# Per-layer schedule for the GpSimd S5 phase tables: start block, steps per weight block, and matching spill points on the sync queue

A Trainium2 kernel in raw Bass, reviewed for correctness before it was run.

## The reference

~~~python
import math
import jax, jax.numpy as jnp
from jax import lax
import numpy as np
D_MODEL = 1024
BATCH = 1
SEQ = 512
DEPTH = 2
CHUNK = 64
N_META = 16
EPS = 1e-6
GLA_HEADS = 4
GLA_DK = D_MODEL // 2 // GLA_HEADS
GLA_DV = D_MODEL // GLA_HEADS
GLA_GATE_RANK = 16
GLA_TAU = 16.0
S5_WIDTH = D_MODEL
S5_GROUP = 16
S5_GROUPS = S5_WIDTH // S5_GROUP
S5_STATE = 64
ATT_HEADS = 16
ATT_KV_HEADS = 2
ATT_HEAD_DIM = 64
ATT_GROUP = ATT_HEADS // ATT_KV_HEADS
WINDOW = 128
WINDOW_CHUNKS = WINDOW // CHUNK
BAND = N_META + WINDOW_CHUNKS * CHUNK
REL_BUCKETS = 32
REL_MAX_DIST = 128
N_BRANCH = 3
GLA_QK_W = GLA_HEADS * GLA_DK
GLA_V_W = GLA_HEADS * GLA_DV
ATT_Q_W = ATT_HEADS * ATT_HEAD_DIM
ATT_KV_W = ATT_KV_HEADS * ATT_HEAD_DIM
IN_SIZES = (GLA_QK_W, GLA_QK_W, GLA_V_W, GLA_GATE_RANK, GLA_V_W,
            S5_WIDTH, S5_WIDTH,
            ATT_Q_W, ATT_KV_W, ATT_KV_W, ATT_Q_W,
            N_BRANCH * D_MODEL)
IN_TOTAL = sum(IN_SIZES)
kernel_name = "hybrid_gla_s5_swa_parallel_gated"
def _rmsnorm(x, g):
    xf = x.astype(jnp.float32)
    y = xf * lax.rsqrt(jnp.mean(xf * xf, axis=-1, keepdims=True) + EPS)
    return (y * g.astype(jnp.float32)).astype(x.dtype)
def _split_in(z):
    out, start = [], 0
    for size in IN_SIZES:
        out.append(z[..., start:start + size])
        start += size
    return out
def _t5_bucket(rel):
    half = REL_BUCKETS // 2
    max_exact = half // 2
    ret = jnp.where(rel > 0, half, 0)
    n = jnp.abs(rel)
    nf = jnp.maximum(n, 1).astype(jnp.float32)
    large = max_exact + (jnp.log(nf / max_exact) / math.log(REL_MAX_DIST / max_exact)
                         * (half - max_exact)).astype(jnp.int32)
    large = jnp.minimum(large, half - 1)
    return ret + jnp.where(n < max_exact, n, large)
def _position_tables(rel_table, n_chunks):
    ci = jnp.arange(n_chunks)[:, None]
    pi = jnp.arange(CHUNK)[None, :]
    q_pos = N_META + ci * CHUNK + pi
    k_pos = [jnp.broadcast_to(jnp.arange(N_META)[None, :], (n_chunks, N_META))]
    k_ok = [jnp.ones((n_chunks, N_META), dtype=bool)]
    for off in range(WINDOW_CHUNKS - 1, -1, -1):
        k_pos.append(N_META + (ci - off) * CHUNK + pi)
        k_ok.append(jnp.broadcast_to(ci >= off, (n_chunks, CHUNK)))
    k_pos = jnp.concatenate(k_pos, axis=1)
    valid = jnp.concatenate(k_ok, axis=1)
    mpos = jnp.arange(N_META)
    b_meta = rel_table[_t5_bucket(mpos[None, :] - mpos[:, None])].astype(jnp.float32)
    b_meta = b_meta.transpose(2, 0, 1).reshape(ATT_KV_HEADS, ATT_GROUP, N_META, N_META)
    b_real = rel_table[_t5_bucket(k_pos[:, None, :] - q_pos[:, :, None])].astype(jnp.float32)
    b_real = b_real.transpose(3, 0, 1, 2).reshape(ATT_KV_HEADS, ATT_GROUP, n_chunks, CHUNK, BAND)
    return b_meta, b_real, valid
def _gla_chunk_states(k, v, log_a):
    g = jnp.cumsum(log_a, axis=2)
    g_end = g[:, :, -1:]
    k_t = k * jnp.exp(g_end - g)
    d_state = jnp.einsum('bnchk,bnchv->bnhkv', k_t, v)
    return d_state, jnp.exp(g_end[:, :, 0])
def _gla_mixer(q, k, v, a_lr, w_a2, b_a, norm_g):
    B, L, _ = q.shape
    q = q.reshape(B, L, GLA_HEADS, GLA_DK) * (GLA_DK ** -0.5)
    k = k.reshape(B, L, GLA_HEADS, GLA_DK)
    v = v.reshape(B, L, GLA_HEADS, GLA_DV)
    log_a = (jax.nn.log_sigmoid(a_lr @ w_a2 + b_a) / GLA_TAU).reshape(B, L, GLA_HEADS, GLA_DK)
    def split(t):
        return t[:, :N_META][:, None], t[:, N_META:].reshape((B, -1, CHUNK) + t.shape[2:])
    qm, qr = split(q)
    km, kr = split(k)
    vm, vr = split(v)
    lm, lr = split(log_a)
    ds_m, dec_m = _gla_chunk_states(km, vm, lm)
    ds_r, dec_r = _gla_chunk_states(kr, vr, lr)
    d_state = jnp.concatenate([ds_m, ds_r], axis=1)
    decay = jnp.concatenate([dec_m, dec_r], axis=1)
    def combine(e1, e2):
        a1, s1 = e1
        a2, s2 = e2
        return a1 * a2, a2[..., None] * s1 + s2
    _, state = lax.associative_scan(combine, (decay, d_state), axis=1)
    o_m = jnp.einsum('bnchk,bnhkv->bnchv', qm, state[:, :1]).reshape(B, N_META, GLA_HEADS, GLA_DV)
    o_r = jnp.einsum('bnchk,bnhkv->bnchv', qr, state[:, 1:]).reshape(B, L - N_META, GLA_HEADS, GLA_DV)
    o = _rmsnorm(jnp.concatenate([o_m, o_r], axis=1), norm_g)
    return o.reshape(B, L, GLA_V_W)
def _complex_affine_combine(e1, e2):
    ar1, ai1, br1, bi1 = e1
    ar2, ai2, br2, bi2 = e2
    return (ar2 * ar1 - ai2 * ai1, ar2 * ai1 + ai2 * ar1,
            ar2 * br1 - ai2 * bi1 + br2, ar2 * bi1 + ai2 * br1 + bi2)
def _s5_mixer(u, a_re, a_im, b_re, b_im, c_re, c_im, d_skip, log_dt, w_glu):
    B, L, _ = u.shape
    ug = u.reshape(B, L, S5_GROUPS, S5_GROUP)
    dt = jnp.exp(log_dt)[:, None]
    mag = jnp.exp(a_re * dt)
    ab_re = mag * jnp.cos(a_im * dt)
    ab_im = mag * jnp.sin(a_im * dt)
    den = a_re * a_re + a_im * a_im
    nr, ni = ab_re - 1.0, ab_im
    cf_re = ((nr * a_re + ni * a_im) / den)[..., None]
    cf_im = ((ni * a_re - nr * a_im) / den)[..., None]
    bb_re = cf_re * b_re - cf_im * b_im
    bb_im = cf_re * b_im + cf_im * b_re
    bu_re = jnp.einsum('blgi,gni->blgn', ug, bb_re)
    bu_im = jnp.einsum('blgi,gni->blgn', ug, bb_im)
    shp = (1, L, S5_GROUPS, S5_STATE)
    _, _, x_re, x_im = lax.associative_scan(
        _complex_affine_combine,
        (jnp.broadcast_to(ab_re[None, None], shp), jnp.broadcast_to(ab_im[None, None], shp), bu_re, bu_im),
        axis=1)
    y = jnp.einsum('blgn,gin->blgi', x_re, c_re) - jnp.einsum('blgn,gin->blgi', x_im, c_im)
    y = y.reshape(B, L, S5_WIDTH) + d_skip * u
    y = jax.nn.gelu(y)
    return y * jax.nn.sigmoid(y @ w_glu)
def _band(meta, real):
    n = real.shape[1]
    blocks = [jnp.broadcast_to(meta[:, None], (meta.shape[0], n) + meta.shape[1:])]
    for off in range(WINDOW_CHUNKS - 1, -1, -1):
        pad = jnp.zeros_like(real[:, :off])
        blocks.append(jnp.concatenate([pad, real[:, :n - off]], axis=1))
    return jnp.concatenate(blocks, axis=2)
def _sink_probs(s, sink):
    m = jnp.maximum(jnp.max(s, axis=-1, keepdims=True), sink)
    p = jnp.exp(s - m)
    return p / (jnp.sum(p, axis=-1, keepdims=True) + jnp.exp(sink - m))
def _swa_mixer(q, k, v, sinks, b_meta, b_real, valid):
    B, L, _ = q.shape
    n = (L - N_META) // CHUNK
    q = q.reshape(B, L, ATT_KV_HEADS, ATT_GROUP, ATT_HEAD_DIM) * (ATT_HEAD_DIM ** -0.5)
    k = k.reshape(B, L, ATT_KV_HEADS, ATT_HEAD_DIM)
    v = v.reshape(B, L, ATT_KV_HEADS, ATT_HEAD_DIM)
    sink = sinks.astype(jnp.float32).reshape(ATT_KV_HEADS, ATT_GROUP, 1, 1)
    qm, km, vm = q[:, :N_META], k[:, :N_META], v[:, :N_META]
    s_m = jnp.einsum('bihgd,bjhd->bhgij', qm, km).astype(jnp.float32) + b_meta
    p_m = _sink_probs(s_m, sink).astype(v.dtype)
    o_m = jnp.einsum('bhgij,bjhd->bihgd', p_m, vm).reshape(B, N_META, ATT_Q_W)
    qr = q[:, N_META:].reshape(B, n, CHUNK, ATT_KV_HEADS, ATT_GROUP, ATT_HEAD_DIM)
    keys = _band(km, k[:, N_META:].reshape(B, n, CHUNK, ATT_KV_HEADS, ATT_HEAD_DIM))
    vals = _band(vm, v[:, N_META:].reshape(B, n, CHUNK, ATT_KV_HEADS, ATT_HEAD_DIM))
    s_r = jnp.einsum('bnihgd,bnjhd->bhgnij', qr, keys).astype(jnp.float32) + b_real
    s_r = jnp.where(valid[:, None, :], s_r, -1e30)
    p_r = _sink_probs(s_r, sink[..., None]).astype(v.dtype)
    o_r = jnp.einsum('bhgnij,bnjhd->bnihgd', p_r, vals).reshape(B, L - N_META, ATT_Q_W)
    return jnp.concatenate([o_m, o_r], axis=1)
def setup_inputs(seed: int = 0) -> dict:
    key = jax.random.key(seed)
    ks = jax.random.split(key, 24)
    f = jnp.float32
    nrm = lambda k, shp, s: jax.random.normal(k, shp, f) * s
    G, N = S5_GROUPS, S5_STATE
    x = nrm(ks[0], (BATCH, SEQ, D_MODEL), 1.0)
    meta_tokens = nrm(ks[1], (N_META, D_MODEL), 1.0)
    rel_bias = nrm(ks[2], (REL_BUCKETS, ATT_HEADS), 0.5)
    norm_g = 1.0 + nrm(ks[3], (DEPTH, D_MODEL), 0.01)
    w_in = nrm(ks[4], (DEPTH, D_MODEL, IN_TOTAL), D_MODEL ** -0.5)
    gla_w_a2 = nrm(ks[5], (DEPTH, GLA_GATE_RANK, GLA_QK_W), GLA_GATE_RANK ** -0.5)
    gla_b_a = nrm(ks[6], (DEPTH, GLA_QK_W), 0.1)
    gla_norm_g = 1.0 + nrm(ks[7], (DEPTH, GLA_DV), 0.01)
    s5_a_re = -0.5 + nrm(ks[8], (DEPTH, G, N), 0.01)
    s5_a_im = jnp.pi * jnp.arange(N, dtype=f)[None, None, :] + nrm(ks[9], (DEPTH, G, N), 0.01)
    s5_b_re = nrm(ks[10], (DEPTH, G, N, S5_GROUP), (2.0 * S5_GROUP) ** -0.5)
    s5_b_im = nrm(ks[11], (DEPTH, G, N, S5_GROUP), (2.0 * S5_GROUP) ** -0.5)
    s5_c_re = nrm(ks[12], (DEPTH, G, S5_GROUP, N), N ** -0.5)
    s5_c_im = nrm(ks[13], (DEPTH, G, S5_GROUP, N), N ** -0.5)
    s5_d = nrm(ks[14], (DEPTH, S5_WIDTH), 1.0)
    s5_log_dt = jax.random.uniform(ks[15], (DEPTH, G), f, math.log(1e-3), math.log(1e-1))
    s5_w_glu = nrm(ks[16], (DEPTH, S5_WIDTH, S5_WIDTH), S5_WIDTH ** -0.5)
    attn_sinks = nrm(ks[17], (DEPTH, ATT_HEADS), 0.5)
    w_gla_out = nrm(ks[18], (DEPTH, GLA_V_W, D_MODEL), GLA_V_W ** -0.5)
    w_s5_out = nrm(ks[19], (DEPTH, S5_WIDTH, D_MODEL), S5_WIDTH ** -0.5)
    w_attn_out = nrm(ks[20], (DEPTH, ATT_Q_W, D_MODEL), ATT_Q_W ** -0.5)
    w_out = nrm(ks[21], (DEPTH, D_MODEL, D_MODEL), D_MODEL ** -0.5)
    final_norm_g = 1.0 + nrm(ks[22], (D_MODEL,), 0.01)
    return {"x": x, "meta_tokens": meta_tokens, "rel_bias": rel_bias, "norm_g": norm_g, "w_in": w_in,
            "gla_w_a2": gla_w_a2, "gla_b_a": gla_b_a, "gla_norm_g": gla_norm_g,
            "s5_a_re": s5_a_re, "s5_a_im": s5_a_im, "s5_b_re": s5_b_re, "s5_b_im": s5_b_im,
            "s5_c_re": s5_c_re, "s5_c_im": s5_c_im, "s5_d": s5_d, "s5_log_dt": s5_log_dt,
            "s5_w_glu": s5_w_glu, "attn_sinks": attn_sinks, "w_gla_out": w_gla_out,
            "w_s5_out": w_s5_out, "w_attn_out": w_attn_out, "w_out": w_out,
            "final_norm_g": final_norm_g}
def reference(x, meta_tokens, rel_bias, norm_g, w_in, gla_w_a2, gla_b_a, gla_norm_g,
              s5_a_re, s5_a_im, s5_b_re, s5_b_im, s5_c_re, s5_c_im, s5_d, s5_log_dt, s5_w_glu,
              attn_sinks, w_gla_out, w_s5_out, w_attn_out, w_out, final_norm_g):
    B = x.shape[0]
    meta = jnp.broadcast_to(meta_tokens[None].astype(x.dtype), (B, N_META, D_MODEL))
    h = jnp.concatenate([meta, x], axis=1)
    L = h.shape[1]
    b_meta, b_real, valid = _position_tables(rel_bias, (L - N_META) // CHUNK)
    for layer in range(DEPTH):
        u = _rmsnorm(h, norm_g[layer])
        (gq, gk, gv, ga, g_gate, s_in, s_gate, aq, ak, av, a_gate, m_gate) = _split_in(u @ w_in[layer])
        y_gla = (_gla_mixer(gq, gk, gv, ga, gla_w_a2[layer], gla_b_a[layer], gla_norm_g[layer])
                 * jax.nn.silu(g_gate)) @ w_gla_out[layer]
        y_s5 = (_s5_mixer(s_in, s5_a_re[layer], s5_a_im[layer], s5_b_re[layer], s5_b_im[layer],
                          s5_c_re[layer], s5_c_im[layer], s5_d[layer], s5_log_dt[layer], s5_w_glu[layer])
                * jax.nn.silu(s_gate)) @ w_s5_out[layer]
        y_att = (_swa_mixer(aq, ak, av, attn_sinks[layer], b_meta, b_real, valid)
                 * jax.nn.silu(a_gate)) @ w_attn_out[layer]
        gates = jax.nn.sigmoid(m_gate).reshape(B, L, N_BRANCH, D_MODEL)
        mix = gates[:, :, 0] * y_gla + gates[:, :, 1] * y_s5 + gates[:, :, 2] * y_att
        h = h + mix @ w_out[layer]
    return _rmsnorm(h, final_norm_g)[:, N_META:]
_drawn_inputs = setup_inputs
def setup_inputs(seed=0):
    import zlib
    import numpy as np
    out = dict(_drawn_inputs(seed))
    spreads = {}
    factors = {'norm_g': 5.897,
     'gla_norm_g': 8.0,
     's5_a_re': 64.0,
     's5_a_im': 33.336,
     's5_b_re': 46.248,
     's5_b_im': 46.664,
     's5_c_re': 46.656,
     's5_c_im': 46.472,
     's5_log_dt': 34.072,
     'attn_sinks': 64.0,
     'final_norm_g': 31.868}
    for name, (base, spread) in spreads.items():
        noise = np.random.default_rng([zlib.crc32(name.encode()), seed]).standard_normal(out[name].shape)
        drawn = base * np.exp(spread * noise) if base else spread * noise
        out[name] = __import__('jax').numpy.asarray(drawn.astype(out[name].dtype))
    for name, factor in factors.items():
        out[name] = (out[name] * factor).astype(out[name].dtype)
    return out
~~~

## The kernel before

This version passed the check below.

Parts that the change does not touch are left out, as marked.

~~~python
import math
from contextlib import ExitStack
import numpy as np
import concourse.bass as bass
from concourse import mybir
F32 = mybir.dt.float32
F32R = mybir.dt.float32r
I32 = mybir.dt.int32
ACT = mybir.ActivationFunctionType
ALU = mybir.AluOpType
AX = mybir.AxisListType
P = 128
D_MODEL = 1024
SEQ = 512
DEPTH = 2
CHUNK = 64
N_META = 16
L = N_META + SEQ
HALF = L // 2
EPS = 1e-6
KT = D_MODEL // P
N_CHUNKS = SEQ // CHUNK
GLA_HEADS = 4
GLA_DV = 256
GLA_DK = 128
GLA_RANK = 16
GLA_TAU = 16.0
TOK_TILES = 1 + SEQ // P
SLOTS = 3
ATT_HEADS = 16
HEAD_PAIRS = ATT_HEADS // 2
ATT_DIM = 64
SPAN_A = N_META + CHUNK
BAND = SPAN_A + 2 * CHUNK
ATT_PAIRS = SEQ // P
ATT_UNITS = 1 + 4 * ATT_PAIRS
REL_BUCKETS = 32
REL_MAX_DIST = 128
REL_ZERO = 528
REL_COLS = 600
S5_GROUP = 16
S5_STATE = 64
STRIDE = 4
STEPS = L // STRIDE
PAIRS = 32
QUADS = 4
COL = dict(gq=0, gk=512, gv=1024, ga=2048, gg=2064, sin=3088, sg=4112, aq=5136, ak=6160, av=6288,
           ag=6416, mg0=7440, mg1=8464, mg2=9488)
def _interleave(a, b):
    return [x for j in range(KT) for x in ((a, j), (b, j))]
_MERGE0 = _interleave("mg0", "wgla") + [("sin", j) for j in range(KT)]
ATT_STEPS = ATT_UNITS + 2
ATT_FILL = {c: _MERGE0[2 * c - 2:2 * c] if 1 <= c <= 8 else _MERGE0[c + 7:c + 8] if 9 <= c <= 16 else []
            for c in range(ATT_STEPS)}
S5_FLOATS = 2 * QUADS * P + 2 * QUADS * P + QUADS * P + 2 * QUADS * STEPS
AQ_ORDER = [("aq", (j + 4) % 8) for j in range(8)]
BLOCKS = ([("ga", 0)] + [("gk", j) for j in range(4)] + [("gv", j) for j in range(8)]
          + [("gq", j) for j in range(4)] + [("gg", j) for j in range(8)]
          + AQ_ORDER + [("ak", 0), ("av", 0)] + _MERGE0
          + [("ag", j) for j in range(8)] + _interleave("mg2", "watt")
          + [("glu", j) for j in range(8)]
          + [("sg", j) for j in range(8)] + _interleave("mg1", "ws5")
          + [("wout", j) for j in range(8)])
NB = len(BLOCKS)
AT = {name: i for i, name in enumerate(BLOCKS)}
S5F = [("ag", j) for j in range(8)] + _interleave("mg2", "watt")
S5_IN = 3
S5_OUT = {S5_IN + 3 + 2 * j: j for j in range(KT)}
S5_YT, S5_SPLIT = 21, 22
MATS_0 = [("gk", 3)] + [("gv", j) for j in range(1, 8)] + [("gq", 0)]
MATS_1 = [("sg", 6)] + [("ws5", j) for j in (0, 1, 2, 3, 5)] + [("wout", j) for j in (0, 2, 4)]
MATS_AFTER = {b: (m, k) for m, at in enumerate((MATS_0, MATS_1)) for k, b in enumerate(at)}
SPILL_AT = {BLOCKS[AT_ + 1]: (m, k - 1) for m, at in enumerate((MATS_0, MATS_1)) for k, b in enumerate(at)
            for AT_ in (BLOCKS.index(b),) if k}
LOAD_C_AT = {BLOCKS[AT_ + 1]: (m, ([2] if k == 0 else []) + ([k + 3] if k + 3 < KT else []))
             for m, at in enumerate((MATS_0, MATS_1)) for k, b in enumerate(at) for AT_ in (BLOCKS.index(b),)}
PHASE_FIRST = BLOCKS.index(("gv", 0))
PHASE_BASE = 9
PHASE_SPILL = {BLOCKS[PHASE_FIRST + PHASE_BASE + 2 * j]: j for j in range(KT)}
GATES = ("gg", "ag", "sg")
META_KINDS = ("ga", "gk", "gv", "ak", "av", "sin")
MERGES = ("mg0", "mg2", "mg1")
OUTS = ("wgla", "watt", "ws5")
TANHS = [b for b in BLOCKS if b[0] in GATES + MERGES + ("glu",)]
TANH_AT = {name: i for i, name in enumerate(TANHS)}
NT = len(TANHS)
def mat_sums(m):
    return [(m, x) for k in range(KT + 1)
            for x in ([("mbt", k - 1), ("toep", k - 1)] if k else [("ct", 0)])
            + ([("ct", k + 1)] if k + 1 < KT else [])]
def layer_sums(ly):
    head = [("norm", 0)] + [("gate", h) for h in range(4)]
    last = ly == DEPTH - 1
    tail = ([("ktok", t) for t in range(5)] + [("vtok", t) for t in range(5)]
            + [("ds", 0)] + [("go", 0)] * (not last)
            + [x for n in (1, 3, 5, 7) for x in (("ds", n), ("ds", n + 1), ("go", n), ("go", n + 1))]
            + [("gt", n) for n in range(last, 9)]
            + [("vwin", 0)]
            + [(k, c - late) for c in range(ATT_STEPS) for k, late in (("sc", 0), ("ao", 2), ("pt", 1))
               if last <= c - late < ATT_UNITS]
            + [("vre", 0), ("vim", 0)]
            + [x for j in range(KT) for x in (("y", j),) + ((("vre", j + 1), ("vim", j + 1)) if j + 1 < KT else ())])
    return ([(ly, x) for x in head] + (mat_sums(0) if ly == 0 else []) + [(ly, x) for x in tail]
            + (mat_sums(1) if ly == 0 else []))
AUX = ([(-1, ("xin", i)) for i in range(9)] + [(-1, ("prm", 0)), (-1, ("bias", 0)), (-1, ("s5p", 0))]
       + layer_sums(0) + layer_sums(1) + [(1, ("fin", j)) for j in range(KT)])
AUX_AT = {name: i for i, name in enumerate(AUX)}
def rel_buckets():
    rel = np.arange(REL_COLS) - REL_ZERO
    half = REL_BUCKETS // 2
    exact = half // 2
    n = np.abs(rel)
    nf = np.maximum(n, 1).astype(np.float32)
    large = exact + (np.log(nf / np.float32(exact)).astype(np.float32)
                     / np.float32(math.log(REL_MAX_DIST / exact)) * (half - exact)).astype(np.int32)
    large = np.minimum(large, half - 1)
    bucket = np.where(rel > 0, half, 0) + np.where(n < exact, n, large)
    return (np.arange(REL_BUCKETS)[:, None] == bucket[None, :]).astype(np.float32)
def trunk(nc, x, meta_tokens, rel_bias, norm_g, w_in, gla_w_a2, gla_b_a, gla_norm_g, s5_a_re, s5_a_im,
          s5_b_re, s5_b_im, s5_c_re, s5_c_im, s5_d, s5_log_dt, s5_w_glu, attn_sinks, w_gla_out,
          w_s5_out, w_attn_out, w_out, final_norm_g, rel_onehot, out):
    ctx = ExitStack()
    with ctx:
        top = [(nc.sbuf_base + 31) // 32 * 32]
        def sb(name, shape, dt=F32, at=None):
            size = int(np.prod(shape[1:])) * 4
            size = (size + 31) // 32 * 32
            if at is None:
                at = top[0]
                top[0] += size
# ... lines 131 to 136 left out
        WIDE = KT * L * 4
        o_h = top[0]
        H = sb("residual", [P, KT, L])
        Z4 = sb("s5_steps", [P, KT, QUADS, STEPS], at=[o_h, o_h + WIDE])
        UH = sb("u_hi", [P, KT, L], F32R)
        o_ul = top[0]
        UL = sb("u_lo", [P, KT, L], F32R)
        o_mix = top[0]
        MIX = sb("mix", [P, KT, L])
        o_yh = top[0]
        YH = sb("y_hi", [P, KT, L], F32R)
        XIN = sb("x_tokens", [P, 4, D_MODEL], at=[o_yh, o_yh + WIDE])
        o_yl = top[0]
        YL = sb("y_lo", [P, KT, L], F32R)
        O = sb("o_branch", [P, KT, L], at=[o_yl, o_yl + WIDE])
        MIN = sb("meta_in", [N_META, D_MODEL], at=[o_yl, o_yl + WIDE])
        o_w = top[0]
        WR = sb("w_raw", [P, SLOTS, KT, P])
        WL = sb("w_lo", [P, SLOTS, KT, P], F32R, at=[o_w, o_w + SLOTS * KT * P * 4])
        WH = sb("w_hi", [P, SLOTS, KT, P], F32R)
        ID = sb("identity", [P, P])
        ONES = sb("ones", [P, P])
        EYE32 = sb("eye_by_quadrant", [P, 32])
        r = [o_h, o_h + WIDE]
        BW = sb("bias_window", [P, ATT_HEADS, 3 * CHUNK], at=r)
        BM = sb("bias_meta", [P, ATT_PAIRS, ATT_HEADS, N_META], at=r)
        BMM = sb("bias_meta_meta", [N_META, ATT_HEADS, N_META])
        RESET = sb("chunk_reset", [P, L])
        PRM = sb("params", [P, 52])
        NG = PRM[:, 0:24].rearrange("p (l k) -> p l k", k=KT)
        BA = PRM[:, 24:32].rearrange("p (l h) -> p l h", h=GLA_HEADS)
        GN = PRM[:, 32:36].rearrange("p (l m) -> p l m", m=2)
        SD = PRM[:, 36:52].rearrange("p (l k) -> p l k", k=KT)
        S5P = sb("s5_params", [P, DEPTH, 3, PAIRS])
        r = [o_yl + 4096, o_yl + WIDE]
        PRS = sb("params_rows", [52, P], at=r)
        S5R = sb("s5_rows", [P, P], at=r)
        LDR = sb("s5_dt_rows", [DEPTH * PAIRS, 2], at=r)
        LDB = sb("s5_dt_wide", [DEPTH * PAIRS, 2, S5_STATE], at=r)
        SINK = sb("sinks", [P, DEPTH, ATT_HEADS])
        WA2 = sb("gla_wa2", [GLA_RANK, DEPTH, 512])
        APW = sb("s5_powers", [P, 2, DEPTH, PAIRS, 5])
        AB = sb("s5_a", [P, 3, DEPTH, PAIRS])
        CF = sb("s5_in_factor", [P, 2, DEPTH, PAIRS])
        DEC = sb("gla_chunk_decay", [P, 4, 9])
        r = [o_mix + 4096, o_mix + 8192]
        SP_ = sb("s5_small", [P, 12, DEPTH, PAIRS], at=r)
        IK = sb("s5_int", [P, DEPTH, PAIRS], I32, at=r)
        WARM = sb("act_table", [P, 8])
        o_tmp = top[0]
        TA = sb("tmp_act", [P, 2, L])
        TD = sb("tmp_dve", [P, 2, L])
        base, end = top[0], nc.sbuf_usable_end // 32 * 32
        r = [base, end]
        GQ = sb("gla_q", [P, 4, L], at=r)
        o_gk = r[0]
        GK = sb("gla_k", [P, 4, L], at=r)
        o_gg = r[0]
        GG = sb("gla_decay", [P, 4, L], at=r)
        o_ktok = r[0]
        KTOK = sb("gla_k_tok", [P, TOK_TILES, 512], at=r)
        o_vtok = r[0]
        VTOK = sb("gla_v_tok", [P, TOK_TILES, 1024], at=r)
        ST = sb("gla_state", [P, 2, 4, GLA_DV], at=r)
        ALR = sb("gla_rank", [P, L], at=[o_yh, o_yh + WIDE])
        OT0 = sb("gla_o_tok_meta", [P, 2, GLA_DV], at=[o_yh, o_yh + WIDE])
        OT_B = sb("gla_o_tok_b", [P, 4, 2, GLA_DV], at=[o_gk, o_gg])
        r = [o_gg, o_ktok]
        OT_A = sb("gla_o_tok_a", [P, 4, 2, GLA_DV], at=r)
        OSS = sb("gla_o_squares", [P, 9, 2], at=r)
        OSD = sb("gla_o_std", [P, 9, 2], at=r)
        r = [base, end]
        Z = sb("s5_in", [P, KT, STRIDE, STEPS], at=r)
        o_aq = r[0]
        AQ = sb("att_q", [P, KT, L], at=r)
        o_att = r[0]
        AKD = sb("att_k", [P, 2, L], at=r)
        AV = sb("att_v", [P, L], at=r)
        AVX = sb("att_v_split", [P, ATT_PAIRS - 1, SPAN_A], at=r)
        VA = sb("att_v_a", [SPAN_A, ATT_PAIRS, P], at=r)
        VB = sb("att_v_b", [P, ATT_PAIRS, P], at=r)
        SC = sb("att_scores", [P, 2, 4, BAND], at=r)
        SCM = sb("att_scores_meta", [N_META, ATT_HEADS, N_META], at=r)
        PTA = sb("att_pt_a", [SPAN_A, 4 * P], at=r)
        PTB = sb("att_pt_b", [P, 4 * P], at=r)
        MX = sb("att_max", [P, ATT_HEADS], at=r)
        NMX = sb("att_neg_max", [P, ATT_HEADS], at=r)
        SMM = sb("att_sum", [P, ATT_HEADS], at=r)
        ES = sb("att_sink_term", [P, ATT_HEADS], at=r)
        r = [base, base + WIDE]
        MM = sb("s5_prod", [P, 4, L], at=r)
        RR = sb("s5_rot", [P, 2, QUADS, STEPS], at=r)
        XX = sb("s5_state", [P, 2, QUADS, STEPS], at=r)
        GH = sb("s5_gelu_hi", [P, KT, L], F32R, at=[o_aq, o_aq + WIDE])
        GL = sb("s5_gelu_lo", [P, KT, L], F32R, at=[o_h, o_h + WIDE])
        MSB = sb("s5_loaded", [P, 2, S5_FLOATS], at=[o_att, end])
# ... lines 233 to 247 left out
        MB = [mat_buffers(0, [o_mix + 8192, o_mix + WIDE], [o_vtok, end]),
              mat_buffers(1, [o_aq, o_aq + WIDE], [o_att, end])]
        r = [o_yh + 2112, o_yh + WIDE]
        PB = sb("s5_phase_ones", [P, 2, PAIRS, 12], at=r)
        PS = sb("s5_phase_twelves", [P, 2, PAIRS, 11], at=r)
        PT = sb("s5_phase_tmp", [P, 2, QUADS * STEPS], at=r)
        PHO = sb("s5_phase", [P, 2, QUADS * STEPS], at=r)
# ... lines 255 to 258 left out
        BROW = sb("bias_rows", [ATT_HEADS, REL_COLS], at=[o_mix, o_mix + WIDE])
        MXH = sb("mix_hi", [P, KT, L], F32R, at=[base, end])
        MXL = sb("mix_lo", [P, KT, L], F32R, at=[o_mix, o_mix + WIDE])
        U = sb("u_full", [P, KT, L], at=[o_ul, o_ul + WIDE])
        r = [o_ul - WIDE, o_mix]
        XO = sb("out_tokens", [P, 4, D_MODEL], at=r)
        r[0] = o_ul
        FG = sb("final_scale", [P, D_MODEL], at=r)
        FSQ = sb("out_squares", [P, 2, 4, P], at=r)
        FSS = sb("out_sums", [P, 4, KT], at=r)
        FV = sb("out_var", [P, 2, 4], at=r)
        RING = ctx.enter_context(nc.psum_tensor("ring", [P, 4, 512], F32))
        AX_ = ctx.enter_context(nc.psum_tensor("aux", [P, 4, 512], F32))
        MATD = nc.dram_tensor("s5_matrices", [DEPTH, KT, P, S5_FLOATS], F32).ap()
        FD = nc.dram_tensor("bias_skew", [CHUNK, ATT_HEADS, REL_COLS], F32).ap()
        def sem(name):
            return ctx.enter_context(nc.semaphore(name))
# ... lines 276 to 356 left out
        W_DRAM = dict(wgla=w_gla_out, watt=w_attn_out, ws5=w_s5_out, glu=s5_w_glu, wout=w_out)
        HD = nc.dram_tensor("residual_spill", [P, KT, L], F32).ap()
# ... lines 359 to 362 left out
        def _(sp):
# ... lines 364 to 382 left out
            def load_block(n):
                ly, b = divmod(n, NB)
                kind, j = BLOCKS[b]
                if n >= SLOTS:
                    sp.wait_ge(block_done, n - SLOTS + 1)
# ... lines 388 to 411 left out
            def spill_mats(m, j):
# ... lines 413 to 421 left out
                for p in range(STRIDE):
                    sp.dma_start(mat_part(d, "toep")[32 * p:32 * p + 32].rearrange("i (q x) -> q i x", q=QUADS),
                                 MB[m]["toep"][:, 32 * p:32 * p + P]).then_inc(mats_spilled[j % 2], 16)
            def spill_phase(ly, j):
                sp.wait_ge(phase_ready, 8 * ly + j + 1)
                sp.dma_start(mat_part(MATD[ly, j], "phase"), PHO[:].rearrange("p r x -> p (r x)")
                             ).then_inc(phase_spilled, 16)
            const(SINK[:], attn_sinks.rearrange("(o l) h -> o l h", o=1).broadcast_to([P, DEPTH, ATT_HEADS]))
            load_b(0)
            load_c(0, 0)
            load_c(0, 1)
            sp.wait_ge(bias_rows_sb, 1)
            sp.dma_start(FD.rearrange("i h r -> h i r"),
                         BROW[:].unsqueeze(1).broadcast_to([ATT_HEADS, CHUNK, REL_COLS])).then_inc(
                bias_rows_out, 16)
            def bias_view(start, n_rows, n_keys):
                return bass.AP(FD.tensor, start,
                               [[ATT_HEADS * REL_COLS - 1, n_rows], [REL_COLS, ATT_HEADS], [1, n_keys]])
            def load_bias(ly):
                if ly == 0:
                    sp.wait_ge(bias_rows_out, 16)
                    sp.dma_start(BMM[:], bias_view(REL_ZERO, N_META, N_META)).then_inc(bias_in, 16)
                sp.wait_ge(h_spilled, 16 * ly + 16)
                for half in range(2):
                    rows = slice(64 * half, 64 * half + 64)
                    sp.dma_start(BW[rows, :, CHUNK * half:CHUNK * half + 2 * CHUNK],
                                 bias_view(REL_ZERO - CHUNK, CHUNK, 2 * CHUNK)).then_inc(bias_in, 16)
                    for p in range(ATT_PAIRS):
                        sp.dma_start(BM[rows, p],
                                     bias_view(REL_ZERO - N_META - P * p - CHUNK * half, CHUNK, N_META)
                                     ).then_inc(bias_in, 16)
            for ly in range(DEPTH):
                for b in range(NB):
                    n = ly * NB + b
                    name = BLOCKS[b]
                    if name == _MERGE0[0]:
                        evacuated(sp, ly, ("ak", 0))
                        sp.dma_start(AKD[64:128, 0, :], AKD[0:64, 0, :]).then_inc(akd_loaded, 16)
                        sp.dma_start(AKD[0:64, 1, :], AKD[64:128, 1, :]).then_inc(akd_loaded, 16)
                    if name == AQ_ORDER[0]:
                        load_bias(ly)
                    if name == ("gk", 0):
                        sp.wait_ge(u_ready, KT * ly + KT)
                        sp.dma_start(HD, H[:]).then_inc(h_spilled, 16)
                    if name in SPILL_AT and ly == 0:
                        spill_mats(*SPILL_AT[name])
                    if name in LOAD_C_AT and ly == 0:
                        for j in LOAD_C_AT[name][1]:
                            load_c(LOAD_C_AT[name][0], j)
                    if name in PHASE_SPILL:
                        spill_phase(ly, PHASE_SPILL[name])
                    if name == ("sg", 0) and ly == 0:
                        aux_result(sp, 0, ("y", 6))
                        aux_result(sp, 0, ("y", 7))
                        load_b(1)
                        load_c(1, 0)
                        load_c(1, 1)
                    if name == ("ag", 0):
                        evacuated(sp, ly, ("sin", 6), ("sin", 7))
                        sp.wait_ge(h_spilled, 16 * ly + 16)
                        sp.wait_ge(smax_ready, unit(ly, ATT_UNITS - 1))
                    if name in (("ag", 0), ("ag", 1)):
                        for q in (2 * name[1], 2 * name[1] + 1):
                            for p in range(STRIDE):
                                sp.dma_start(Z4[32 * p:32 * p + 32, :, q, :],
                                             Z[32 * q:32 * q + 32, :, STRIDE - 1 - p, :]).then_inc(
                                                 steps_loaded, 16)
                    if name == S5F[S5_YT]:
                        aux_read(sp, ly, ("y", 6))
                        aux_read(sp, ly, ("y", 7))
                        for q in range(QUADS):
                            for t in range(STRIDE):
                                sp.dma_start(Z[32 * q:32 * q + 32, :, t, :],
                                             Z4[32 * t:32 * t + 32, :, q, :]).then_inc(yt_loaded, 16)
                    if name == ("sg", 0):
                        sp.wait_ge(yt_loaded, 256 * ly + 256)
                        sp.dma_start(H[:], HD).then_inc(h_back, 16)
                    if name == ("wout", 0) and ly == DEPTH - 1:
                        produced(sp, ly, ("mg1", KT - 1))
                        sp.dma_start(FG[:], final_norm_g.rearrange("(o d) -> o d", o=1).broadcast_to([P, D_MODEL])
                                     ).then_inc(fg_loaded, 16)
                    if n + SLOTS < DEPTH * NB:
                        load_block(n + SLOTS)
            for i in range(2):
                for e in range(2):
                    t = 2 * e + i
                    sp.wait_ge(out_ready[e], i + 1)
                    sp.dma_start(out[0, P * t:P * t + P, :], XO[:, t]).then_inc(out_stored, 16)
            sp.wait_ge(out_stored, 64)
        @block.gpsimd
        def _(pool):
            n_step = [0]
            def link(ins):
                n_step[0] += 1
                ins.then_inc(pool_step, 1)
                pool.wait_ge(pool_step, n_step[0])
            link(pool.memset(ID[:], 0.0))
            pool.memset(ONES[:], 1.0).then_inc(id_ready, 1)
# ... lines 520 to 532 left out
            def phases(ly):
# ... lines 534 to 544 left out
                    link(pool.tensor_tensor(t[1], a[1], b[0], ALU.mult))
                    yield pool.tensor_tensor(o[1], t[0], t[1], ALU.add)
                def powers(buf, n):
                    size = 1
                    while size < n - 1:
                        k = min(size, n - 1 - size)
                        shape = [P, PAIRS, k]
                        for ins in product([buf[:, ri, :, 1 + size:1 + size + k] for ri in range(2)],
                                           [buf[:, ri, :, 1:1 + k] for ri in range(2)],
                                           [buf[:, ri, :, size:size + 1].broadcast_to(shape) for ri in range(2)],
                                           None, shape[1:]):
                            link(ins)
                        size += k
                        yield
                pool.wait_ge(phase_in, 1)
                if ly:
                    produced(pool, ly - 1, ("ws5", KT - 1))
                for buf in (PB, PS):
                    pool.memset(buf[:, 0, :, 0:1], 1.0)
                    link(pool.memset(buf[:, 1, :, 0:1], 0.0))
                for ri in range(2):
                    link(pool.tensor_copy(PB[:, ri, :, 1:2], AB[:, ri, ly].unsqueeze(2)))
                yield from powers(PB, 12)
                for ins in product([PS[:, ri, :, 1:2] for ri in range(2)], [PB[:, ri, :, 11:12] for ri in range(2)],
                                   [PB[:, ri, :, 1:2] for ri in range(2)], None, [PAIRS, 1]):
                    link(ins)
                yield
                yield from powers(PS, 11)
                for j in range(KT):
                    qs = slice(QUADS * j, QUADS * j + QUADS)
                    shape = [P, QUADS, 11, 12]
                    if ly or j:
                        pool.wait_ge(phase_spilled, 16 * (8 * ly + j))
                    for ins in product([PHO[:, ri].rearrange("p (q a b) -> p q a b", a=11, b=12) for ri in range(2)],
                                       [PS[:, ri, qs].unsqueeze(3).broadcast_to(shape) for ri in range(2)],
                                       [PB[:, ri, qs].unsqueeze(2).broadcast_to(shape) for ri in range(2)],
                                       None, shape[1:]):
                        n_step[0] += 1
                        ins.then_inc(pool_step, 1)
                        pool.wait_ge(pool_step, n_step[0])
                        last = ins
                        yield
                    pool.engine_nop().then_inc(phase_ready, 1)
            for ly in range(DEPTH):
                work = phases(ly)
                for b in range(NB):
                    lo_part(ly * NB + b)
                    if b >= PHASE_FIRST:
                        next(work, None)
        @block.tensor
        def _(pe):
            def aux_take(ly, name):
                h, k = aux(ly, name)
                if k:
                    pe.wait_ge(aux_free[h], k)
                return h
            def moving(kind, t, c0, c1):
                if kind == "glu" and c0 == N_META:
                    return t.rearrange("p (s c) -> p s c", s=STRIDE)[:, :, N_META // STRIDE:]
                return t[:, c0:c1]
            def project_as_made(ly, b, xh, xl, made, base):
                t0 = first(ly, b[0])
                n = ly * NB + AT[b]
                r, k = ring(ly, b)
                if k:
                    pe.wait_ge(slot_free[r], k)
                pe.wait_ge(hi_ready, n + 1)
                pe.wait_ge(lo_ready, n + 1)
                for kt in range(KT):
                    pe.wait_ge(made, base + kt + 1)
                    for term, (w, xx) in enumerate(((WH, xh), (WL, xh), (WH, xl))):
                        for hf, c0, c1 in column_parts(t0):
                            last = pe.matmul(RING[:, 2 * r + hf, 0:c1 - c0], w[:, n % SLOTS, kt, :],
                                             moving(b[0], xx[:, kt], c0, c1),
                                             start=(term == 0 and kt == 0),
                                             stop=(term == 2 and kt == KT - 1))
                last.then_inc(block_done, 1)
            def project(ly, b, xh, xl):
                t0 = first(ly, b[0])
                n = ly * NB + AT[b]
                r, k = ring(ly, b)
                if k:
                    pe.wait_ge(slot_free[r], k)
                pe.wait_ge(hi_ready, n + 1)
                for term, (w, xx) in enumerate(((WH, xh), (WH, xl), (WL, xh))):
                    if term == 2:
                        pe.wait_ge(lo_ready, n + 1)
                    for kt in range(KT):
                        for hf, c0, c1 in column_parts(t0):
                            last = pe.matmul(RING[:, 2 * r + hf, 0:c1 - c0], w[:, n % SLOTS, kt, :],
                                             moving(b[0], xx[:, kt], c0, c1),
                                             start=(term == 0 and kt == 0),
                                             stop=(term == 2 and kt == KT - 1))
                last.then_inc(block_done, 1)
            def filler(ly, b):
                if b[0] in OUTS:
                    if b[1] == 0:
                        project_as_made(ly, b, YH, YL, ylo_ready, 32 * ly + 8 * OUTS.index(b[0]))
                    else:
                        project(ly, b, YH, YL)
# ... lines 645 to 725 left out
            for ly in range(DEPTH):
# ... lines 727 to 730 left out
                for hd in range(GLA_HEADS):
# ... lines 732 to 735 left out
                    last.then_inc(aux_full[h], 1)
                for b in BLOCKS[1:17]:
                    project(ly, b, UH, UL)
                    mat_turn(ly, b)
                pe.wait_ge(kdec_ready, 4 * ly + 4)
                for t in range(TOK_TILES):
# ... lines 742 to 745 left out
                    last.then_inc(aux_full[h], 1)
                evacuated(pe, ly, ("gv", 6), ("gv", 7))
                for t in range(TOK_TILES):
                    h = aux_take(ly, ("vtok", t))
# ... lines 750 to 753 left out
                    last.then_inc(aux_full[h], 1)
                evacuated(pe, ly, ("gq", 2), ("gq", 3))
                for t in range(TOK_TILES):
                    aux_read(pe, ly, ("ktok", t))
# ... lines 758 to 959 left out
        def _(act):
# ... lines 961 to 969 left out
            def tanh_consumed(t):
# ... lines 971 to 976 left out
                else:
                    evacuated(act, ly, (OUTS[MERGES.index(kind)], j))
            def y_hi(k, src, j):
                t0 = first(k // 24, "gg")
                act.wait_ge(y_ready, k + 1)
                act.activation(YH[:, j, t0:], src[:, t0:], ACT.Copy).then_inc(yhi_ready, 1)
            def take(ly, b):
# ... lines 984 to 996 left out
                elif kind == "ga":
                    act.activation(two(ALR[0:GLA_RANK]), ps[0:GLA_RANK], ACT.Copy).then_inc(free, 1)
                elif kind == "gq":
                    act.activation(two(GQ[:, j], t0), ps, ACT.Copy, scale=GLA_DK ** -0.5).then_inc(free, 1)
                elif kind == "gk":
                    act.activation(two(GK[:, j]), ps, ACT.Copy).then_inc(free, 1)
                elif kind == "gv":
                    act.activation(two(O[:, j]), ps, ACT.Copy).then_inc(free, 1)
                elif kind == "aq":
# ... lines 1006 to 1065 left out
            for ly in range(DEPTH):
# ... lines 1067 to 1107 left out
                def block_turn(b):
# ... lines 1109 to 1111 left out
                    take(ly, b)
                for b in BLOCKS:
                    kind, j = b
                    if b in _MERGE0 or b in S5F:
                        continue
                    block_turn(b)
                    if kind == "gv" and j % 2 == 0:
                        log_sigmoid(j // 2)
                        if j:
                            decay_to_end(j // 2 - 1)
                    if b == ("gq", 0):
                        decay_to_end(3)
                        act.activation(DEC[:, :, 0:1], GG[:, :, N_META - 1:N_META], ACT.Exp,
# ... lines 1125 to 1137 left out
                    mat_turn(ly, b)
                    if b == ("gq", 3):
                        all_spilled(act, ly)
                        for t in range(TOK_TILES):
# ... lines 1142 to 1245 left out
        def _(dve):
# ... lines 1247 to 1299 left out
            def take(ly, b):
# ... lines 1301 to 1307 left out
                if kind in GATES:
                    g = GATES.index(kind)
                    t = ly * NT + TANH_AT[b]
                    dve.wait_ge(tanh_ready, 24 * ly + 8 * g + j + 1)
# ... lines 1312 to 1341 left out
                else:
                    g = OUTS.index(kind)
                    evacuated(dve, ly, (MERGES[g], j))
                    t = ly * NT + TANH_AT[(MERGES[g], j)]
# ... lines 1346 to 1358 left out
            def gla_gates(ly):
                for hd in range(GLA_HEADS):
                    h = aux_result(dve, ly, ("gate", hd))
                    dve.tensor_scalar(two(GG[:, hd]), halves(aslot(h)), BA[:, ly, hd:hd + 1], None, ALU.add
                                      ).then_inc(aux_free[h], 1)
                dve.wait_ge(reset_ready, 2)
# ... lines 1365 to 1424 left out
            def gla_norm(ly):
                def scaled(n):
                    for hp in range(2):
                        last = dve.tensor_scalar(otok(n)[:, hp], otok(n)[:, hp], OSS[:, n, hp:hp + 1], None, ALU.mult)
                    last.then_inc(otok_ready, 1)
                def scaled_meta():
                    for rows in (slice(0, N_META), slice(64, 64 + N_META)):
                        for hp in range(2):
                            last = dve.tensor_scalar(OT0[rows, hp], OT0[rows, hp], OSS[rows, 0, hp:hp + 1], None,
                                                     ALU.mult)
                    last.then_inc(otok_ready, 1)
# ... lines 1436 to 1467 left out
            def attention(ly):
# ... lines 1469 to 1485 left out
                def softmax(u):
# ... lines 1487 to 1505 left out
                    tt(es, SINK[:, ly, hd], mx, ALU.subtract)
                    dve.tensor_scalar(NMX[:, 0:4], mx, -1.0, None, ALU.mult).then_inc(smax_ready, 1)
                    dve.wait_ge(exp_ready, unit(ly, u))
                    link(tt(sm, sm, es, ALU.add))
# ... lines 1510 to 1524 left out
            def exponential(o, x, k, r, q):
                link(dve.tensor_scalar(x, x, -87.0, 88.0, ALU.max, ALU.min))
                link(dve.tensor_scalar(k, x, 1.4426950408889634, 12582912.0, ALU.mult, ALU.add))
                link(dve.tensor_scalar(k, k, 12582912.0, None, ALU.subtract))
                link(dve.scalar_tensor_tensor(r, k, -0.693359375, x, ALU.mult, ALU.add))
                link(dve.scalar_tensor_tensor(r, k, 2.12194440e-4, r, ALU.mult, ALU.add))
                link(dve.tensor_scalar(q, r, 1.0 / 5040, None, ALU.mult))
                for f in (720, 120, 24, 6, 2, 1):
                    link(dve.scalar_tensor_tensor(q, q, 1.0 / f, r, ALU.add, ALU.mult))
                link(dve.tensor_scalar(IK[:], k, 127.0, None, ALU.add))
                link(dve.tensor_scalar(IK[:], IK[:], 23, None, ALU.logical_shift_left))
                link(dve.scalar_tensor_tensor(o, q, 1.0, IK[:].bitcast(F32), ALU.add, ALU.mult))
            def double_angle(s, c, t):
# ... lines 1538 to 1547 left out
            def s5_prepare():
# ... lines 1549 to 1555 left out
                link(dve.tensor_scalar(k, phi, 1.0 / (2 * math.pi), 12582912.0, ALU.mult, ALU.add))
                link(dve.tensor_scalar(k, k, 12582912.0, None, ALU.subtract))
                c1 = 6.28125
                c2 = float(np.float32(2 * math.pi - c1).view(np.uint32) & np.uint32(0xFFFFF000))
# ... lines 1560 to 1564 left out
                link(dve.scalar_tensor_tensor(r, k, -c3, r, ALU.mult, ALU.add))
                link(dve.tensor_scalar(r, r, 0.25, None, ALU.mult))
                yield
                link(tt(t2, r, r, ALU.mult))
                link(dve.tensor_scalar(s, t2, 1.0 / 362880, None, ALU.mult))
                for f in (-5040.0, 120.0, -6.0):
                    link(dve.scalar_tensor_tensor(s, s, 1.0 / f, t2, ALU.add, ALU.mult))
                link(dve.scalar_tensor_tensor(s, s, 1.0, r, ALU.add, ALU.mult))
                link(dve.tensor_scalar(c, t2, -1.0 / 3628800, None, ALU.mult))
                for f in (40320.0, -720.0, 24.0, -2.0):
                    link(dve.scalar_tensor_tensor(c, c, 1.0 / f, t2, ALU.add, ALU.mult))
                link(dve.tensor_scalar(c, c, 1.0, None, ALU.add))
                yield
                double_angle(s, c, t1)
# ... lines 1579 to 1592 left out
                dve.reciprocal(den, den)
                link(dve.tensor_scalar(nr, pw(0, 1), 1.0, None, ALU.subtract))
                tt(t1, nr, are, ALU.mult)
                link(tt(t2, pw(1, 1), aim, ALU.mult))
# ... lines 1597 to 1614 left out
            def input_matrix(m):
                dve.wait_ge(s5_par, 32 * m + 32)
                BB, BT, SB_ = MB[m]["bb"], MB[m]["bt"], MB[m]["b"]
# ... lines 1618 to 1625 left out
            def s5_matrices(m, j):
                if j >= 2:
                    spilled(dve, m, j - 2)
                MM, CAM, CT = MB[m]["prod"], MB[m]["cam"][:, j % 2], MB[m]["ct"][j % 2]
                BB, MBM = MB[m]["bb"], MB[m]["mbm"]
# ... lines 1631 to 1657 left out
                products(BB[:, :, qs], 4, MBM[:, 0], MBM[:, 1], False)
                link(dve.tensor_scalar(MB[m]["dsk"][:], EYE32[:], SD[:, m, j:j + 1], None, ALU.mult))
                dve.engine_nop().then_inc(mats_ready, 1)
            def s5_scan(ly, j):
# ... lines 1662 to 1706 left out
            aux_read(dve, -1, ("s5p", 0))
            next(prepare)
            next(prepare)
            for ly in range(DEPTH):
                inverse_rms(ly, ("norm", 0))
# ... lines 1712 to 1727 left out
                gla_norm(ly)
                for b in BLOCKS:
                    kind, j = b
                    if b in _MERGE0 or kind == "gg" or (b in S5F and b != ("ag", 0)):
# ... lines 1732 to 1771 left out
            for t in (0, 1):
                dve.tensor_scalar(XO[:, t], XO[:, t], FV[:, 0, t:t + 1], None, ALU.mult).then_inc(out_ready[0], 1)
_INS = ["x", "meta_tokens", "rel_bias", "norm_g", "w_in", "gla_w_a2", "gla_b_a", "gla_norm_g", "s5_a_re",
        "s5_a_im", "s5_b_re", "s5_b_im", "s5_c_re", "s5_c_im", "s5_d", "s5_log_dt", "s5_w_glu",
        "attn_sinks", "w_gla_out", "w_s5_out", "w_attn_out", "w_out", "final_norm_g"]
def kernel(**inputs):
# ... lines 1778 to 1781 left out
    for name in _INS:
        a = np.ascontiguousarray(inputs[name])
        arrays[f"in_{name}"] = a
        args.append(nc.dram_tensor(f"in_{name}", a.shape, mybir.dt.from_np(a.dtype), kind="ExternalInput").ap())
    a = rel_buckets()
    arrays["rel_onehot"] = a
    args.append(nc.dram_tensor("rel_onehot", a.shape, F32, kind="ExternalInput").ap())
    args.append(nc.dram_tensor("out_0", (1, SEQ, D_MODEL), F32, kind="ExternalOutput").ap())
# ... lines 1790 to 1793 left out
~~~

## The change

The S5 phase tables are built on GpSimd in small steps between the `lo_part` calls of the weight blocks, and the sync queue spills each finished table to DRAM. The change makes that schedule depend on the layer. Layer 0 starts later, at `("gq", 0)`, and takes two generator steps per block, which keeps GpSimd free during the early blocks. Layer 1 keeps the old start and pace. `PHASE_SPILL` becomes one dictionary per layer so that the sync queue picks up each table at the new block.

~~~diff
--- before.py
+++ after.py
@@ -73,11 +73,12 @@
 SPILL_AT = {BLOCKS[AT_ + 1]: (m, k - 1) for m, at in enumerate((MATS_0, MATS_1)) for k, b in enumerate(at)
             for AT_ in (BLOCKS.index(b),) if k}
 LOAD_C_AT = {BLOCKS[AT_ + 1]: (m, ([2] if k == 0 else []) + ([k + 3] if k + 3 < KT else []))
              for m, at in enumerate((MATS_0, MATS_1)) for k, b in enumerate(at) for AT_ in (BLOCKS.index(b),)}
-PHASE_FIRST = BLOCKS.index(("gv", 0))
-PHASE_BASE = 9
-PHASE_SPILL = {BLOCKS[PHASE_FIRST + PHASE_BASE + 2 * j]: j for j in range(KT)}
+PHASE_FIRST = (BLOCKS.index(("gq", 0)), BLOCKS.index(("gv", 0)))
+PHASE_STEPS = (2, 1)
+PHASE_BASE = (7, 9)
+PHASE_SPILL = [{BLOCKS[PHASE_FIRST[ly] + PHASE_BASE[ly] + (2 * j) // PHASE_STEPS[ly]]: j for j in range(KT)} for ly in range(DEPTH)]
 GATES = ("gg", "ag", "sg")
 META_KINDS = ("ga", "gk", "gv", "ak", "av", "sin")
 MERGES = ("mg0", "mg2", "mg1")
 OUTS = ("wgla", "watt", "ws5")
@@ -467,10 +468,10 @@
                         spill_mats(*SPILL_AT[name])
                     if name in LOAD_C_AT and ly == 0:
                         for j in LOAD_C_AT[name][1]:
                             load_c(LOAD_C_AT[name][0], j)
-                    if name in PHASE_SPILL:
-                        spill_phase(ly, PHASE_SPILL[name])
+                    if name in PHASE_SPILL[ly]:
+                        spill_phase(ly, PHASE_SPILL[ly][name])
                     if name == ("sg", 0) and ly == 0:
                         aux_result(sp, 0, ("y", 6))
                         aux_result(sp, 0, ("y", 7))
                         load_b(1)
@@ -588,10 +589,11 @@
             for ly in range(DEPTH):
                 work = phases(ly)
                 for b in range(NB):
                     lo_part(ly * NB + b)
-                    if b >= PHASE_FIRST:
-                        next(work, None)
+                    if b >= PHASE_FIRST[ly]:
+                        for _ in range(PHASE_STEPS[ly]):
+                            next(work, None)
         @block.tensor
         def _(pe):
             def aux_take(ly, name):
                 h, k = aux(ly, name)
~~~

## The check

The check is the build for the chip, then a run in the instruction-level simulator with its race detector on. The run must end, and the outputs must be finite and agree with the reference within bounds. The ways it can end:

A. it passes
B. a data race: two accesses to the same memory (SBUF, PSUM or DRAM) that nothing orders, a PSUM bank conflict among them
C. a semaphore race: a wait that different increments can meet, or an increment or clear that is not ordered with a wait and can change what the wait sees
D. deadlock or hang: instructions wait on each other for ever, whether the build finds the cycle, the simulator stops, or the run times out
E. NaN or inf turns up in an output or on the way
F. wrong values: finite, but they differ from the reference by more than the check allows
G. a read of memory that was never written or still holds another tile's data, or an access out of bounds
H. the build refuses the kernel: no space, an operand or instruction that the hardware rules do not allow, or a check of the builder such as low-precision accumulation
I. the chip stops the program with an error

## The review, before the run

**What moves.** Only the interleaving of `next(work, None)` with `lo_part` on GpSimd, and the place of `spill_phase` on the sync queue. Arithmetic, shapes, dtypes and buffers are unchanged, so the risk lies in the waits that tie the two queues together.

**Block indices.** ga is 0, gk 1–4, gv 5–12, gq 13–16, gg 17–24 and aq starts at 25. Layer 0 therefore has `PHASE_FIRST` 13 and spills table j at index 13+7+j = 20+j. Layer 1 spills at 14+2j, as before.

**Generator steps.** `powers(PB, 12)` runs with size 1, 2, 4, 8 and gives four yields. The product into `PS` gives one. `powers(PS, 11)` gives four. That is nine setup yields.

Each j then yields once per instruction that `product` yields. Part of `product` is not shown, but two per table is the only count that lets the earlier, passing schedule run. One per table would have stalled that schedule at j=3, and three would have made the sync queue wait for a block not yet loaded.

So `phase_ready` for table j is incremented inside `next` number 12+2j. The same call then enters table j+1 and meets `pool.wait_ge(phase_spilled, 16 * (8 * ly + j))`.

**The two-sided constraint.** Let GpSimd signal and then block at block p, and let the sync queue spill at block s.
- GpSimd must reach p. Before iteration s the sync queue has loaded blocks up to s+2, so p ≤ s+2.
- The sync queue must reach s. Iteration s−1 ends in `load_block(s+2)`, whose `sp.wait_ge(block_done, n - SLOTS + 1)` needs block_done ≥ s, so block s−1 must be finished on TensorE. `project` waits `pe.wait_ge(lo_ready, n + 1)`, so `lo_part(s-1)` must have run. GpSimd is stopped after `lo_part(p)`, so s ≤ p+1.

**Old schedule, and layer 1 now.** p = 16+2j and s = 14+2j, so s = p−2. This is the lower edge and is legal.

**New layer 0.** Block 13+i makes calls 2i+1 and 2i+2. Call 12 is the second call at i=5, so p = 18. The spill is at s = 20 = p+2, one beyond the limit.

Traced for j=0:
- GpSimd finishes `lo_part(18)`, makes call 11 and then call 12. It increments `phase_ready` to 1 and waits for `phase_spilled` ≥ 16.
- The only increment of `phase_spilled` is in `spill_phase`, at the top of sync iteration 20.
- Sync iteration 19 first issues `load_block(22)`, which waits for block_done ≥ 20, so block 19 (`("gg", 2)`) must be done.
- Block 19 on TensorE needs lo_ready ≥ 20. That is `lo_part(19)`, queued on GpSimd behind the blocked wait.

GpSimd waits for sync, sync for TensorE and TensorE for GpSimd. No other shown code increments `phase_spilled` or could supply `lo_part(19)`. With this pace a layer-0 base of 3 to 6 satisfies both limits for every j; 7 does not.

**Checked and found safe.**
- `PHASE_SPILL` keys: eight distinct names per layer, 20–27 for layer 0.
- `phase_ready` counts: `8 * ly + j + 1` still matches one nop per table. The generator has ample calls left to finish.
- `PHO` reuse: the `phase_spilled` wait still guards the next table's writes against the spill DMA. That correct guard is also the link that closes the cycle.
- `PB`, `PS`, `PT` over the YH region: layer 0 starts later than before, so earlier users of the region have more time. `ALR` and `OT0` end within the first 2112 bytes, below these buffers.
- Semaphore increments: no new increments or waits, only a new order.
- Numerics and builder rules: the same instructions and operands as before.

**Least trust.** The pair `PHASE_BASE = (7, 9)` and `PHASE_STEPS = (2, 1)`, in its layer-0 entry. The remaining doubt is the unseen body of `lo_part`: if `lo_ready` were advanced by another engine, the cycle would break.

Chances: A 4%, B 2%, C 1%, D 91%, E 0.5%, F 0.5%, G 0.5%, H 0.5%, I 0%.

Forecast: D

## The result

The version deadlocked.

~~~text
DeadlockException: Deadlock detected!
simulate(): machine quiescent with 40 timeline(s) still parked — deadlock:
  core 0 I-1218: parked on SemWait { wait: SyncWait { sync_type: semaphore, id: 172, ant_name: Some("phase_spilled"), wait_mode: sem_ge_imm, wait_value: Some(16), wait_reg: None }, receive_overhead_ns: 35 }
  core 0 I-1219: parked on DeviceAcquire { device: Engine { engine: Pool, component: WAIT_STAGE }, role: OTHER, parts: DeviceParts { mask: 65535, mode: 0 } }
  core 0 I-1221: parked on DeviceAcquire { device: Engine { engine: Pool, component: WAIT_STAGE }, role: OTHER, parts: DeviceParts { mask: 65535, mode: 0 } }
  core 0 I-1223: parked on DeviceAcquire { device: Engine { engine: Pool, component: WAIT_STAGE }, role: OTHER, parts: DeviceParts { mask: 65535, mode: 0 } }
  core 0 I-14796: parked on SemWait { wait: SyncWait { sync_type: semaphore, id: 105, ant_name: Some("block_done"), wait_mode: sem_ge_imm, wait_value: Some(20), wait_reg: None }, receive_overhead_ns: 4 }
  core 0 I-17172: parked on SemWait { wait: SyncWait { sync_type: semaphore, id: 105, ant_name: Some("block_done"), wait_mode: sem_ge_imm, wait_value: Some(20), wait_reg: None }, receive_overhead_ns: 11 }
  core 0 I-336: parked on SemWait { wait: SyncWait { sync_type: semaphore, id: 105, ant_name: Some("block_done"), wait_mode: sem_ge_imm, wait_value: Some(20), wait_reg: None }, receive_overhead_ns: 0 }
  core 0 I-3382: parked on DeviceAcquire { device: Engine { engine: PE, component: WAIT_STAGE }, role: OTHER, parts: DeviceParts { mask: 65535, mode: 0 } }
  core 0 I-3382: parked on SemWait { wait: SyncWait { sync_type: semaphore, id: 104, ant_name: Some("lo_ready"), wait_mode: sem_ge_imm, wait_value: Some(20), wait_reg: None }, receive_overhead_ns: 29 }
  core 0 I-3383: parked on DeviceAcquire { device: Engine { engine: PE, component: WAIT_STAGE }, role: OTHER, parts: DeviceParts { mask: 65535, mode: 0 } }
  core 0 I-3384: parked on DeviceAcquire { device: Engine { engine: PE, component: WAIT_STAGE }, role: OTHER, parts: DeviceParts { mask: 65535, mode: 0 } }
  core 0 I-3385: parked on DeviceAcquire { device: Engine { engine: PE, component: WAIT_STAGE }, role: OTHER, parts: DeviceParts { mask: 65535, mode: 0 } }
  core 0 I-3386: parked on DeviceAcquire { device: Engine { engine: PE, component: WAIT_STAGE }, role: OTHER, parts: DeviceParts { mask: 65535, mode: 0 } }
  core 0 I-3387: parked on DeviceAcquire { device: Engine { engine: PE, component: WAIT_STAGE }, role: OTHER, parts: DeviceParts { mask: 65535, mode: 0 } }
[cut]
~~~

## Why

**The fault** is the layer-0 entry of `PHASE_BASE = (7, 9)` taken with the layer-0 pace in `PHASE_STEPS = (2, 1)`. Together they place the layer-0 `spill_phase` of tables 0 to 6 one block too late on the sync queue; after table 7 the layer-0 generator ends without a further wait.

**Code order on each queue, layer 0, table j = 0:**
- GpSimd: `lo_part(18)`, then two `next(work, None)` calls. The second increments `phase_ready` and goes on into table 1, where it meets `pool.wait_ge(phase_spilled, 16 * (8 * ly + j))`, value 16. `lo_part(19)` comes after that wait.
- Sync: iteration 19 ends in `load_block(22)`, whose `sp.wait_ge(block_done, n - SLOTS + 1)` asks for 20. The spill of table 0, the shown source of `phase_spilled`, opens iteration 20.
- TensorE: for block 19 it executes `pe.wait_ge(lo_ready, n + 1)`, value 20. Only after that block does `block_done` become 20.

So GpSimd waits for a spill that sync has not reached. Sync waits for block 19 to finish, and TensorE waits for `lo_part(19)`, which is queued behind GpSimd's own wait.

**The arithmetic.** Setup yields nine times and each table twice. The signal for table j falls in call 12+2j, which at two calls per block from block 13 is block p = 18+j. The spill stands at s = 13+7+j = 20+j. Sync can reach s only if block s−1 is done, so s ≤ p+1. GpSimd can reach p only if it is loaded, so p ≤ s+2. Here s = p+2.

**The message agrees, value by value.** It shows a wait for `phase_spilled` to reach 16, one for `lo_ready` to reach 20 and three for `block_done` to reach 20. A TensorE wait for `lo_ready` 20 means that blocks 0 to 18 were past that point and block 19 was not, which places GpSimd's stop after `lo_part(18)`. I-3382 is listed both with the `lo_ready` wait and on PE's `WAIT_STAGE`; the other instructions parked on Pool's and PE's `WAIT_STAGE` have numbers just after I-1218 and I-3382 and fit work queued behind these waits.

**Why the version before passed.** There p = 16+2j and s = 14+2j, so both limits held. Layer 1 keeps that schedule.

**Repair.** No repair is shown. The smallest is the layer-0 base alone, for example `PHASE_BASE = (6, 9)`, which gives s = 19+j = p+1. By the same arithmetic any value from 3 to 6 meets both limits for every j, and 5 (s = p) leaves a block of slack above. This would remove the cycle itself, since the spill then precedes the load that needs the blocked `lo_part`. Not run.

The list of dictionaries, the two lookups `PHASE_SPILL[ly]` and the layer-0 start at `("gq", 0)` need no change under that repair.

**Not settled.** The two yields per table are inferred from the earlier schedule that passed, because part of `product` is left out, although the values in the message fit. The message does not name the engines of the three `block_done` waits; one fits `load_block(22)`, and the others may be engines that evacuate block 19. The list of 40 parked timelines is cut. Whether a repaired version meets anything later is unknown.

## On a chip

It would also hang on a chip, because the cycle is made of ordinary semaphore waits in the in-order programs of three engines and no timing opens it. This rests on the code; the Trainium skill's page "Debugging Trainium Hangs" counts an unsatisfiable set of semaphore waits among the causes of a hang, and an execute that outlives its timeout ends in `NRT_TIMEOUT` or status 1204.

## The review in hindsight

The review forecast D, and the tool's values are those it had worked out: `phase_spilled` 16, `block_done` 20 and `lo_ready` 20. The deciding step was to treat the handshake as bounded on both sides, p ≤ s+2 and s ≤ p+1, and to put block numbers into it. It recovered the yields per table by asking which count let the earlier, passing schedule run, and it tested one and three per table against that.

It kept open whether `lo_ready` might be advanced elsewhere; the parked TensorE wait closes that doubt.

One check was half done. For `PB`, `PS` and `PT` over the `YH` region it argued that layer 0 starts later and that `ALR` and `OT0` end below these buffers, and said nothing of when the work ends. The same step counts give the last signal at block 25, against block 30 before, so the omission did no harm here.

## What to carry to other kernels

When one queue spills a buffer at a fixed block and another queue fills it between pieces of work that the first depends on, waiting for the spill before each refill, the spill position has a lower and an upper limit. Derive both from the prefetch depth (here `SLOTS`) and from the waits in the load, then put in numbers for every trip. A change of pace on the producer moves its stop points, so recompute them from the number of yields before choosing the consumer's new base. Check too what the producer still has queued behind its wait: here that was the `lo_part` that the consumer's progress needed.
